# A change to a kernel

A Trainium2 kernel in raw Bass. Each change is traced through the code before it is run; then its result is given, and at the end why.

## The inputs

From the reference program:

~~~python
D_MODEL = 1024
BATCH = 1
SEQ = 512
DEPTH = 1
CHUNK = 64
N_MEM = 256
EPS = 1e-6
A_HEADS = 16
A_KV_HEADS = 2
A_HEAD_DIM = 64
A_GROUP = A_HEADS // A_KV_HEADS
WINDOW = 128
WIN_CHUNKS = WINDOW // CHUNK
KEY_SPAN = WIN_CHUNKS * CHUNK
REL_BUCKETS = 32
REL_MAX_DIST = WINDOW
X_HEADS = 4
X_HEAD_DIM = 128
POOL_WINDOWS = (2, 4, 8, 16)
POOL_GROUPS = len(POOL_WINDOWS)
POOL_GROUP_DIM = 128
POOL_WIDTH = POOL_GROUPS * POOL_GROUP_DIM
N_BRANCH = 3
D_FF = -(-8 * D_MODEL // 768) * 256
A_Q = A_HEADS * A_HEAD_DIM
A_KV = A_KV_HEADS * A_HEAD_DIM
X_Q = X_HEADS * X_HEAD_DIM
IN_COLS = A_Q + 2 * A_KV + X_Q + POOL_WIDTH + N_BRANCH * D_MODEL
kernel_name = "hybrid_swa_sink_pool_memxattn_block"
_drawn_inputs = setup_inputs
def setup_inputs(seed: int = 0) -> dict:
    key = jax.random.key(seed)
    ks = jax.random.split(key, 24)
    f32 = jnp.float32
    def nrm(k, shape, fan_in):
        return jax.random.normal(k, shape, f32) * (fan_in ** -0.5)
    def gain(k, shape):
        return jnp.ones(shape, f32) + 0.02 * jax.random.normal(k, shape, f32)
    L = DEPTH
    return {
        "x": jax.random.normal(ks[0], (BATCH, SEQ, D_MODEL), f32),
        "mem": jax.random.normal(ks[1], (BATCH, N_MEM, D_MODEL), f32),
        "norm_mix_pre": gain(ks[2], (L, D_MODEL)),
        "norm_mix_post": gain(ks[3], (L, D_MODEL)),
        "norm_mem": gain(ks[4], (L, D_MODEL)),
        "w_in": nrm(ks[5], (L, D_MODEL, IN_COLS), D_MODEL),
        "rel_bias": 0.1 * jax.random.normal(ks[6], (REL_BUCKETS, A_HEADS), f32),
        "attn_sinks": 0.5 * jax.random.normal(ks[7], (L, A_HEADS), f32),
        "w_mem_kv": nrm(ks[8], (L, D_MODEL, 2 * X_Q), D_MODEL),
        "w_pool_map": nrm(ks[9], (L, POOL_GROUPS, POOL_GROUP_DIM, POOL_GROUP_DIM), POOL_GROUP_DIM),
        "pool_scale": gain(ks[10], (L, POOL_WIDTH)),
        "w_branch_a": nrm(ks[11], (L, A_Q, D_MODEL), A_Q),
        "w_branch_x": nrm(ks[12], (L, X_Q, D_MODEL), X_Q),
        "w_branch_p": nrm(ks[13], (L, POOL_WIDTH, D_MODEL), POOL_WIDTH),
        "w_out": nrm(ks[14], (L, D_MODEL, D_MODEL), D_MODEL),
        "norm_ffn_pre": gain(ks[15], (L, D_MODEL)),
        "norm_ffn_post": gain(ks[16], (L, D_MODEL)),
        "w_ffn_gate": nrm(ks[17], (L, D_MODEL, D_FF), D_MODEL),
        "w_ffn_up": nrm(ks[18], (L, D_MODEL, D_FF), D_MODEL),
        "w_ffn_down": nrm(ks[19], (L, D_FF, D_MODEL), D_FF),
    }
def setup_inputs(seed=0):
    import zlib
    import numpy as np
    out = dict(_drawn_inputs(seed))
    spreads = {}
    factors = {'norm_mix_pre': 3.073,
     'norm_mix_post': 3.653,
     'norm_mem': 8.0,
     'rel_bias': 14.997,
     'attn_sinks': 64.0,
     'pool_scale': 9.841,
     'norm_ffn_pre': 3.447,
     'norm_ffn_post': 51.976}
    for name, (base, spread) in spreads.items():
        noise = np.random.default_rng([zlib.crc32(name.encode()), seed]).standard_normal(out[name].shape)
        drawn = base * np.exp(spread * noise) if base else spread * noise
        out[name] = __import__('jax').numpy.asarray(drawn.astype(out[name].dtype))
    for name, factor in factors.items():
        out[name] = (out[name] * factor).astype(out[name].dtype)
    return out
~~~

## The kernel

This version passes the check below. Parts that the changes do not touch are left out, as marked.

~~~python
import math
from contextlib import ExitStack
import numpy as np
import concourse.bass as bass
from concourse import mybir
F32 = mybir.dt.float32
F32R = mybir.dt.float32r
BF16 = mybir.dt.bfloat16
ALU = mybir.AluOpType
ACT = mybir.ActivationFunctionType
AX_X = mybir.AxisListType.X
P = 128
SEQ, D, N_MEM = 512, 1024, 256
TT, MT, KT = SEQ // P, N_MEM // P, D // P
CHUNK = 64
NC_ = SEQ // CHUNK
A_HEADS, HD, GROUPS = 16, 64, 2
KEYS = 2 * CHUNK
X_HEADS = 4
# ... lines 20 to 30 left out
PIN_COL = QX_COL + X_HEADS * P
GATE_COL = PIN_COL + 4 * P
A_UNITS = GROUPS * NC_ // 2
X_UNITS = X_HEADS
# ... lines 35 to 51 left out
    large = exact + (np.log(np.maximum(n, 1) / exact) / np.log(KEYS / exact) * (nb - exact)).astype(np.int32)
    ids = (rel > 0) * nb + np.where(n < exact, n, np.minimum(large, nb - 1))
    cuts = [0] + [i for i in range(1, len(ids)) if ids[i] != ids[i - 1]] + [len(ids)]
    return [(a, b, int(ids[a])) for a, b in zip(cuts, cuts[1:])]
def products():
# ... lines 57 to 63 stand in the diff
    steps += [[("pin", g)] for g in range(4)]
    def gates(jp):
        return [[("gate", 6 * jp + 2 * b + i)] for b in range(3) for i in range(2)]
    def merge(jp):
        a = [[("a", 2 * jp)], [("a", 2 * jp + 1)]]
        return a + [[("p", j), ("x", j)] for j in (2 * jp, 2 * jp + 1)]
    steps += gates(0) + gates(1)
    steps += merge(0) + gates(2) + merge(1) + gates(3) + merge(2) + merge(3)
    steps[MEM_SUM].append(("mem_sum", 0))
    steps[MEM_SUM + 2].append(("mem_scale", 0))
    first = steps.index([("pin", 0)])
    for g in range(4):
        steps[first + 3 + 2 * g].append(("map", g))
    n = len(steps)
    stream = [("step", s) for s in range(n)]
    for c, at in ((1, n - 2), (0, n - 6)):
        stream[at:at] = [("out", 2 * c), ("out", 2 * c + 1)]
    stream += [("out", k) for k in range(4, KT)]
    stream += [("ffn", e) for e in range(4)]
    stream += [("down", k) for k in range(FT)]
    return steps, stream
def encoder_block(nc, x, mem_t, g_mix_pre, g_mix_post, g_mem, w_in, rel_bias, sinks, w_mem_kv, w_pool_map,
                  pool_scale, w_branch_a, w_branch_x, w_branch_p, w_out, g_ffn_pre, g_ffn_post,
                  w_gate, w_up, w_down, out):
    steps, stream = plan()
    NS = len(steps)
    tiles = [t for s in steps for t in s]
    tile_no = {t: n for n, t in enumerate(tiles)}
    step_end = np.cumsum([len(s) for s in steps]).tolist()
    at_stream = {g: n for n, g in enumerate(stream)}
    UNIT0 = steps.index([("q", 5)])
    copied_kinds = ("mem", "k", "v", "q", "qx", "pin", "gate")
    copied_no, merged_no = {}, {}
    for t in tiles:
        d = copied_no if t[0] in copied_kinds else merged_no
        d[t] = len(d) + 1
    def ap(t, offset, pattern):
        return bass.AP(t.tensor, t.offset + offset, pattern)
    def row_bcast(v, n=D):
        return ap(v, 0, [[0, P], [1, n]])
    BASE = 16512
    def sb(name, kb, shape, dt=F32):
        return nc.alloc_sbuf_tensor_at(name, shape, dt, offset=BASE + int(kb * KB))
    raw = [sb(f"raw{i}", 8 * i, [P, 2, 1024]) for i in range(2)]
    narrow_at = [16, 24, 32, 196]
    w_hi = [sb(f"w_hi{i}", a, [P, 8, P], F32R) for i, a in enumerate(narrow_at)]
    w_lo = [sb(f"w_lo{i}", a + 4, [P, 8, P], F32R) for i, a in enumerate(narrow_at)]
    hT_hi, hT_lo = sb("hT_hi", 40, [P, KT, SEQ], F32R), sb("hT_lo", 56, [P, KT, SEQ], F32R)
    memT_hi, memT_lo = sb("memT_hi", 72, [P, KT, N_MEM], F32R), sb("memT_lo", 80, [P, KT, N_MEM], F32R)
    gates = sb("gates", 72, [P, 12, SEQ])
    k_dup = sb("k_dup", 96, [P, GROUPS, CHUNK + SEQ])
    v_c = sb("v_c", 100.5, [P, NC_, P])
    raw_early = sb("raw_early", 104.5, [P, 2, 1024])
    bias = sb("bias", 104.5, [P, GROUPS, 4, KEYS])
    mv = sb("mv", 108.5, [P, MT, X_HEADS, P])
# ... lines 119 to 121 left out
    mrg_hi, mrg_lo = sb("mrg_hi", 96, [P, KT, SEQ], F32R), sb("mrg_lo", 112, [P, KT, SEQ], F32R)
    oa_hi, oa_lo = sb("oa_hi", 128, [P, 8, SEQ], F32R), sb("oa_lo", 144, [P, 8, SEQ], F32R)
    x_in = sb("x_in", 128, [P, TT, D])
    memT_in = sb("memT_in", 144, [P, KT, N_MEM])
    square0 = sb("square0", 152, [P, D])
    mem_sq = sb("mem_sq", 160, [P, KT, N_MEM])
    diag = sb("diag", 168, [P, MT, P])
# ... lines 129 to 135 stand in the diff
    qx = sb("qx", 192, [P, X_HEADS, SEQ])
    mk = sb("mk", 200, [P, X_HEADS, N_MEM])
    mixed = [sb(f"mixed{i}", 192 + 2 * i, [P, SEQ]) for i in range(2)]
    part = sb("part", 200, [P, SEQ])
    out_at = [40, 48, 56, 64, 72, 80, 88, 196]
    wo_hi = [sb(f"wo_hi{k}", a, [P, D], F32R) for k, a in enumerate(out_at)]
    wo_lo = [sb(f"wo_lo{k}", a + 4, [P, D], F32R) for k, a in enumerate(out_at)]
    x1 = sb("x1", 128, [P, TT, D])
    g_post_b = sb("g_post_b", 144, [P, D])
    h2 = {}
    for i, b in enumerate(("B11", "B21", "B12", "B22")):
        h2[b] = [sb(f"{b}_{part}", 148 + 8 * i + 4 * m, [P, 4, 2 * P], F32R) for m, part in enumerate(("hi", "lo"))]
    for i, b in enumerate(("T1", "T2", "T3", "T4")):
        h2[b] = [sb(f"{b}_{part}", 40 + 8 * i + 4 * m, [P, 4, 2 * P], F32R) for m, part in enumerate(("hi", "lo"))]
    y = [sb(f"y{i}", 180 + 4 * i, [P, D]) for i in range(2)]
    g_ffn_pre_b = sb("g_ffn_pre_b", 188, [P, D])
    f = sb("f", 84, [P, FT, SEQ])
    plain = {b: sb(f"{b}_f32", 112 + 4 * i, [P, 4, 2 * P]) for i, b in enumerate(("B11", "B21", "B12", "B22"))}
    plain |= {b: sb(f"{b}_f32", 96 + 4 * i, [P, 4, 2 * P]) for i, b in enumerate(("T1", "T2", "T3", "T4"))}
    sums = [sb("sum_odd", 180, [P, 4, 2 * P]), sb("sum_even", 184, [P, 4, 2 * P])]
    op_at = [72, 76, 80, 16, 20, 24, 28]
    op_slot = [[sb(f"op{i}_{part}", a, [P, 4, 2 * P], F32R) for a, part in zip(at, ("hi", "lo"))]
               for i, at in enumerate(((72, 76), (80, 192), (16, 20), (24, 28)))]
    up_out, gate_out = sb("up_out", 32, [P, 2, SEQ]), sb("gate_out", 36, [P, 2, SEQ])
    kept = {u: sb(u, 196 + 2 * n, [P, 2, 2 * P]) for n, u in enumerate(("U1", "U2", "U3"))}
    y_post = [sb(f"y_post{i}", 32 + 4 * i, [P, D]) for i in range(2)]
# ... lines 162 to 171 left out
    ident = sb("ident", 206, [P, P])
# ... lines 173 to 186 left out
    rstd = small("rstd", [P, 20])
# ... lines 188 to 195 left out
    NORM_X, NORM_MIX, NORM_POST, NORM_MEM = 0, TT, 3 * TT, 4 * TT
    norm_parts = [1] * NORM_MIX + [2, 1] * TT + [2] * TT
    norm_part = [sum(norm_parts[:n]) for n in range(len(norm_parts))]
    with ExitStack() as ctx:
        pair = [ctx.enter_context(nc.psum_tensor(f"pair{i}", [P, 2, SEQ], F32)) for i in range(4)]
        def bk(i):
            return pair[i // 2][:, i % 2, :]
        def row_bank(t, h):
            return bk(2 * PAIR_OF[t] + h)
# ... lines 205 to 207 left out
        for n, t in enumerate(tiles):
            step = next(i for i, end in enumerate(step_end) if n < end)
            free = 3 if UNIT0 - 2 <= step <= UNIT0 + 2 * UNITS + 1 else 4
            last = {b: m for m, b in enumerate(bank_of)}
            b = min(range(free), key=lambda i: last.get(i, -1))
            bank_of.append(b)
            bank_before[n] = last.get(b)
        last_in_o_bank = max(n for n, b in enumerate(bank_of) if b == O_BANK and n < step_end[UNIT0])
        first_in_o_bank = min(n for n, b in enumerate(bank_of) if b == O_BANK and n >= step_end[UNIT0])
        def sem(name):
            return ctx.enter_context(nc.semaphore(name))
        raw_in = [sem(f"raw_in{i}") for i in range(2)]
        early_in = sem("early_in")
        mem_loaded = [sem(f"mem_loaded{i}") for i in range(2)]
        x_loaded = [sem(f"x_loaded{i}") for i in range(TT)]
        x_again = [sem(f"x_again{i}") for i in range(TT)]
        gain_loaded = {n: sem(f"gain_{n}") for n in ("mem", "pre", "post", "ffn_pre", "ffn_post")}
        rel_loaded, rel_built, rel_saved, bias_loaded = (sem(n) for n in ("rel_loaded", "rel_built", "rel_saved", "bias_loaded"))
        smalls_loaded = sem("smalls_loaded")
        consts_ready, pads_ready, warmed = sem("consts_ready"), sem("pads_ready"), sem("warmed")
        ones_ready = sem("ones_ready")
        pool_chain, vec_chain = sem("pool_chain"), sem("vec_chain")
        weights_hi, weights_split = sem("weights_hi"), sem("weights_split")
        half_in, half_hi, half_split = sem("half_in"), sem("half_hi"), sem("half_split")
        mem_hi_done, mem_split = sem("mem_hi_done"), sem("mem_split")
        mem_squared, mem_summed, mem_rstd_ready, diag_ready = (sem(n) for n in ("mem_squared", "mem_summed", "mem_rstd_ready", "diag_ready"))
        squares_summed, rstd_ready = sem("squares_summed"), sem("rstd_ready")
        rows_normed, rows_turned, turned_hi, turned_split = (sem(n) for n in ("rows_normed", "rows_turned", "turned_hi", "turned_split"))
# ... lines 236 to 241 stand in the diff
        out_full, rows_gained, x1_ready = sem("out_full"), sem("rows_gained"), sem("x1_ready")
        ffn_full, silu_ready, f_ready, f_hi_done, f_split = (sem(n) for n in ("ffn_full", "silu_ready", "f_ready", "f_hi_done", "f_split"))
        plain_ready, t_hi_done, t_split = sem("plain_ready"), sem("t_hi_done"), sem("t_split")
        block_in = {b: sem(f"{b}_in") for b in ("A11", "A12", "A21", "A22")}
        sums_ready = sem("sums_ready")
        ops_hi, ops_split, product_done = sem("ops_hi"), sem("ops_split"), sem("product_done")
        kept_ready, blocks_out, silu_done = sem("kept_ready"), sem("blocks_out"), sem("silu_done")
        down_used, down_full, result_ready, stored = (sem(n) for n in ("down_used", "down_full", "result_ready", "stored"))
# ... lines 250 to 254 left out
        def chunk_halves(first):
# ... lines 256 to 261 left out
            else:
                t, i = steps[n][0]
                if t == "p":
                    return [v[:, :, P * i:P * i + 2 * P] for v in (wp_v, wx_v)]
                if t == "mem":
# ... lines 267 to 269 left out
                elif t == "gate":
                    v, col = w_in_v, GATE_COL + D * (i % 6 // 2) + 2 * P * (i // 6)
# ... lines 272 to 276 left out
        def raw_view(s):
            r = raw_of(s // 2)
            if stream[s][0] in ("out", "down"):
                return r[:, s % 2, :]
            return r[:, :, :].rearrange("p a (k c) -> p (a k) c", c=2 * P)[:, :, P * (s % 2):P * (s % 2) + P]
        def split_at(s):
            kind, n = stream[s]
            if kind == "step":
                return w_hi[n % 3][:, :, :], w_lo[n % 3][:, :, :]
            if kind == "ffn":
                return w_hi[n % 4][:, :, :], w_lo[n % 4][:, :, :]
            if kind == "out":
                return wo_hi[n][:, :], wo_lo[n][:, :]
            return wd_hi[n % ND][:, :], wd_lo[n % ND][:, :]
# ... lines 291 to 297 stand in the diff
                eng.wait_ge(tile_full, len(tiles))
                eng.wait_ge(mrg_split, KT)
            elif kind == "ffn" and n < 3:
                eng.wait_ge(tile_full, len(tiles))
            elif kind == "ffn" and n == 3:
                eng.wait_ge(out_full, TT)
            elif kind == "down" and n < 2:
                if n == 0:
                    eng.wait_ge(ops_split, OPS * PAIRS)
                else:
                    eng.wait_ge(product_done, OPS * (PAIRS - 1) + 6)
            elif kind == "down" and n < ND:
                eng.wait_ge(product_done, OPS * (PAIRS - 1) + n - 1)
# ... lines 311 to 317 stand in the diff
            elif s % 2 == 0:
                eng.wait_ge(raw_in[s // 2 % 2], raw_count(s // 2))
            wait_split_free(eng, s)
            eng.activation(split_at(s)[0], raw_view(s), ACT.Copy).then_inc(weights_hi, 1)
        def split_lo(eng, s):
            eng.wait_ge(weights_hi, s + 1)
            hi, lo = split_at(s)
            eng.tensor_tensor(lo, raw_view(s), hi.bitcast(F32), ALU.subtract).then_inc(weights_split, 1)
        def stream_upto(step):
            return at_stream[("step", min(step + 2, NS - 1))] + 1
# ... lines 328 to 331 left out
        def unit_at(step, phase):
            u, r = divmod(step - UNIT0, 2)
            return u if r == phase and 0 <= u < UNITS else None
        def o_at(u, hi):
            kind, a, b = unit_of(u)
            if kind == "a":
                at = 2 * CHUNK * b
                v = (oa_hi if hi else oa_lo)[:, 4 * a:4 * a + 4, at:at + 2 * CHUNK]
                return v.rearrange("p j (c t) -> p c j t", c=2)
            return (ox_hi if hi else ox_lo)[:, a, :]
        def o_psum(u):
            v = bk(O_BANK)
            return v.rearrange("p (c j t) -> p c j t", c=2, j=4) if u < A_UNITS else v
        def turned_at(e, hi):
            return (hT_hi if hi else hT_lo)[:, e, :]
# ... lines 347 to 353 stand in the diff
            return raw[i][:, :, :].rearrange("p a (k c) -> p (a k) c", c=2 * P)
        def block_of(name):
            if name[0] == "S":
                return sums[(int(name[1]) + 1) % 2][:, :, :]
            k = 4 * (int(name[2]) - 1)
# ... lines 359 to 367 left out
        def h2_at(t, h, hi):
            return h2[f"B{h + 1}{t // 2 + 1}"][0 if hi else 1][:, :, P * (t % 2):P * (t % 2) + P]
        block = ctx.enter_context(nc.Block())
        @block.sync
        def _(sp):
            chunks = len(stream) // 2
            def load_half(c, h, signal):
                src, dst = chunk_halves(stream[2 * c])[h], raw_of(c)[:, h, :]
                if len(src.shape) == 3:
                    dst = dst.rearrange("p (k n) -> p k n", k=4)
                sp.dma_start(dst, src).then_inc(signal, 16)
            def load_chunk(c):
# ... lines 380 to 386 stand in the diff
            for h, signal in enumerate((half_in, raw_in[0])):
                sp.dma_start(memT_in[:, 4 * h:4 * h + 4, :], mem_t[:, 4 * h:4 * h + 4, :]).then_inc(mem_loaded[h], 16)
                load_half(0, h, signal)
            load_chunk(1)
# ... lines 391 to 405 left out
            for i in range(4 * GROUPS):
# ... lines 407 to 410 left out
                g, pr = divmod(i, 4)
# ... lines 412 to 418 left out
            sp.wait_ge(tile_full, len(tiles))
# ... lines 420 to 430 left out
            sp.wait_ge(weights_split, FFN0 + 2)
            load_block("A11", 1)
            load_block("A12", 1)
            sp.wait_ge(weights_split, FFN0 + 4)
# ... lines 435 to 447 left out
            for c in range(first_down, chunks):
# ... lines 449 to 452 left out
                else:
                    sp.wait_ge(weights_split, 2 * c - 2)
# ... lines 455 to 462 left out
        def _(pool):
            pool.memset(ident[:, :], 0.0).then_inc(pool_chain, 1)
            pool.memset(ones[:, :], 1.0).then_inc(ones_ready, 1)
            pool.memset(inv_d[:, :], 1.0 / D).then_inc(ones_ready, 1)
# ... lines 467 to 492 left out
            for m in range(MT):
                c = NORM_MEM + m
                pool.tensor_tensor(rstd[:, c:c + 1], meansq[:, c:c + 1], minus_half[:, :], ALU.pow).then_inc(mem_rstd_ready, 1)
            pool.wait_ge(rows_turned, E_V)
# ... lines 497 to 499 left out
            for g, w in enumerate(POOL_WINDOWS):
                src = pooled[g % 2]
                pool.wait_ge(tile_copied, copied_no[("pin", g)])
                if g >= 1:
                    pool.wait_ge(tile_full, tile_no[("map", g - 1)] + 1)
# ... lines 505 to 512 left out
                pool.tensor_tensor(diff[:, PAD:], diff[:, PAD:], src[:, PAD:], ALU.subtract).then_inc(pool_diff_ready, 1)
# ... lines 514 to 516 left out
            pool.wait_ge(rows_turned, E_V + 2 * TT)
            for t in (1, 2):
                pool.wait_ge(turned_split, E_V + 2 * t + 2)
# ... lines 520 to 528 left out
        def _(act):
# ... lines 530 to 538 left out
            def turn_hi(e):
                act.wait_ge(rows_turned, e + 1)
                act.activation(turned_at(e, True), bk(4 + e % 4), ACT.Copy, scale=g_pre_c[:, e:e + 1]).then_inc(turned_hi, 1)
            def probsT_copy(u):
                act.wait_ge(probs_turned, u + 1)
                act.activation(probs[:, :, :], turned[:, :, :].rearrange("p a (b k) -> p (a b) k", b=4), ACT.Copy)\
                   .then_inc(probsT_ready, 1)
            def exps(u):
# ... lines 547 to 553 left out
                else:
                    flat = probs[:, :, :].rearrange("p (t m) k -> p t (m k)", t=4)
                    for i in range(4):
                        at = N_MEM * (i % 2)
                        ins = act.activation(flat[:, i, :], scores[:, i // 2, at:at + N_MEM], ACT.Exp,
                                             bias=neg_max[:, i:i + 1], scale=X_SCALE, accum_out=row_sum[:, i:i + 1])
                    ins.then_inc(exps_done, 1)
            def o_hi(u):
                act.wait_ge(o_full, u + 1)
                act.activation(o_at(u, True), o_psum(u), ACT.Copy).then_inc(o_hi_done, 1)
            def take(t):
                kind, i = t
                n = tile_no[t]
# ... lines 567 to 573 stand in the diff
                    for g in range(GROUPS):
                        for half in range(2):
                            ins = act.activation(k_dup[64 * half:64 * half + 64, g, CHUNK:],
                                                 src[64 * g:64 * g + 64, :], ACT.Copy)
                    ins.then_inc(tile_copied, 1)
                elif kind == "v":
                    act.activation(vT[:, CHUNK:], src, ACT.Copy).then_inc(tile_copied, 1)
                elif kind == "q":
                    act.activation(q[:, i // 2, :, i % 2, :], src.rearrange("p (c t) -> p c t", c=NC_), ACT.Copy)\
                        .then_inc(tile_copied, 1)
                elif kind == "qx":
                    act.activation(qx[:, i, :], src, ACT.Copy).then_inc(tile_copied, 1)
                elif kind == "pin":
                    if i >= 2:
                        act.wait_ge(pool_diff_ready, i - 1)
                    act.wait_ge(rows_turned, E_V)
                    act.activation(pooled[i % 2][:, PAD:], src, ACT.Copy).then_inc(tile_copied, 1)
                elif kind == "gate":
                    if i >= 12:
                        act.wait_ge(mrg_split, 2 * (i // 6) - 2)
                    act.activation(gates[:, i % 12, :], src, ACT.Copy).then_inc(tile_copied, 1)
                elif kind == "map":
                    act.activation(op_hi[:, i, :], src, ACT.Copy, scale=scale_p[:, i:i + 1]).then_inc(map_hi_done, 1)
            def sigmoids(j):
                for b in range(3):
                    i = 6 * (j // 2) + 2 * b + j % 2
                    act.wait_ge(tile_copied, copied_no[("gate", i)])
                    v = gates[:, i % 12, :]
                    act.activation(v, v, ACT.Sigmoid).then_inc(sigmoid_ready, 1)
            def merged_hi(j):
                act.wait_ge(mixed_ready, j + 1)
                act.activation(mrg_hi[:, j, :], mixed[j % 2][:, :], ACT.Copy).then_inc(mrg_hi_done, 1)
# ... lines 606 to 609 left out
            act.wait_ge(gain_loaded["mem"], 16)
            for h, (loaded, n, done_hi) in enumerate(((half_in, 16, half_hi), (raw_in[0], 16, weights_hi))):
                act.wait_ge(mem_loaded[h], 16)
                for k in range(4 * h, 4 * h + 4):
                    act.activation(memT_hi[:, k, :], memT_in[:, k, :], ACT.Copy, scale=g_mem_c[:, k:k + 1])\
                       .then_inc(mem_hi_done, 1)
                act.wait_ge(loaded, n)
# ... lines 617 to 623 stand in the diff
                if s >= 2 and steps[s - 2][0][0] == "p":
                    merged_hi(steps[s - 2][0][1])
                if s - 1 == X_TURNS[-1]:
                    turned_x(1)
                while done < stream_upto(s):
                    split_hi(act, done)
                    done += 1
                if unit_at(s, 1) is not None:
                    probsT_copy(unit_at(s, 1))
                if s >= 1:
                    for t in steps[s - 1]:
                        if t in copied_no or t[0] == "map":
# ... lines 636 to 647 left out
                if steps[s][0][0] == "a":
                    sigmoids(steps[s][0][1])
            for j in (KT - 2, KT - 1):
                merged_hi(j)
            def h2_hi(t):
                for h in range(2):
                    act.wait_ge(rows_turned, E_V + 2 * t + h + 1)
# ... lines 655 to 671 left out
            def operand_hi(j, m):
# ... lines 673 to 677 left out
                act.activation(op_slot[m % 4][0][:, :, :], op_source(m), ACT.Copy).then_inc(ops_hi, 1)
            def t_hi(b, n):
                act.wait_ge(plain_ready, n)
                act.activation(h2[b][0][:, :, :], plain[b][:, :, :], ACT.Copy).then_inc(t_hi_done, 1)
            def plain_copy(t):
                act.wait_ge(out_full, TT)
                for h in range(2):
                    act.wait_ge(turned_split, E_V + 2 * t + h + 1)
                    act.activation(plain[f"B{h + 1}{t // 2 + 1}"][:, :, P * (t % 2):P * (t % 2) + P], as4(row_bank(t, h)),
                                   ACT.Copy).then_inc(plain_ready, 1)
            def keep(u):
                act.activation(kept[u][:, :, :], both("A"), ACT.Copy).then_inc(kept_ready, 1)
# ... lines 690 to 692 left out
            def down_f_hi(k):
# ... lines 694 to 698 left out
                act.activation(df_hi[k % NF][:, :], f[:, k, :], ACT.Copy).then_inc(f_hi_done, 1)
# ... lines 700 to 712 left out
            act.activation(gate_out[:, 0, :], bk(2), ACT.Silu).then_inc(silu_ready, 1)
            act.wait_ge(ffn_full, 4)
            act.activation(gate_out[:, 1, :], bk(3), ACT.Silu).then_inc(silu_ready, 1)
# ... lines 716 to 758 left out
        def _(dve):
# ... lines 760 to 764 left out
            def norm_rows(dst, src, n, gain):
                dve.wait_ge(rstd_ready, n + 1)
                dve.scalar_tensor_tensor(out=dst, in0=src, scalar=rstd[:, n:n + 1], in1=gain, op0=ALU.mult,
                                         op1=ALU.mult).then_inc(rows_normed, 1)
            def turn_lo(e):
                dve.wait_ge(turned_hi, e + 1)
                dve.scalar_tensor_tensor(out=turned_at(e, False), in0=bk(4 + e % 4), scalar=g_pre_c[:, e:e + 1],
                                         in1=turned_at(e, True).bitcast(F32), op0=ALU.mult, op1=ALU.subtract)\
                   .then_inc(turned_split, 1)
# ... lines 774 to 781 left out
            def maxima(u):
                kind, a, b = unit_of(u)
                dve.wait_ge(scores_full, u + 1)
                if kind == "a":
# ... lines 786 to 791 left out
                    for c in range(2):
                        dve.scalar_tensor_tensor(out=probs[:, 4 * c:4 * c + 4, :].rearrange("p (a b) k -> p a (b k)", a=2),
                                                 in0=scores[:, :, 2 * KEYS * c:2 * KEYS * c + 2 * KEYS], scalar=A_SCALE,
                                                 in1=bias[:, a, :, :].rearrange("p (a b) k -> p a (b k)", a=2),
                                                 op0=ALU.mult, op1=ALU.add).then_inc(scores_read, 1)
# ... lines 797 to 803 left out
                    dve.tensor_scalar(neg_max[:, :], row_max[:, :], -1.0, None, ALU.mult).then_inc(neg_max_ready, 1)
# ... lines 805 to 830 left out
            def merge(t):
# ... lines 832 to 835 left out
                dve.wait_ge(tile_full, n + 1)
# ... lines 837 to 839 left out
                dst = mixed[j % 2] if kind == "a" else part
                dve.tensor_tensor(dst[:, :], bk(bank_of[n]), gate, ALU.mult).then_inc(tile_merged, 1)
# ... lines 842 to 853 left out
            def mem_evicted(t):
# ... lines 855 to 857 left out
                dve.wait_ge(tile_full, n + 1)
                if kind == "mem_sum":
                    c = NORM_MEM
                    dve.tensor_scalar(meansq[:, c:c + MT], src[:, 0:MT], 1.0, EPS, ALU.mult, ALU.add).then_inc(tile_merged, 1)
                else:
                    dve.wait_ge(tile_copied, copied_no[("mem", X_HEADS - 1)])
                    scale = ap(src, 0, [list(src.ap[0]), [0, X_HEADS], [1, N_MEM]])
                    dve.tensor_tensor(mk[:, :, :], mk[:, :, :], scale, ALU.mult).then_inc(tile_merged, 1)
# ... lines 866 to 874 left out
            def mem_diagonal():
                for m in range(MT):
                    dve.wait_ge(mem_rstd_ready, m + 1)
                    dve.tensor_scalar(diag[:, m, :], ident[:, :], rstd[:, NORM_MEM + m:NORM_MEM + m + 1], None, ALU.mult)\
                       .then_inc(diag_ready, 1)
            dve.wait_ge(gain_loaded["mem"], 16)
            for h, (hi_done, signal) in enumerate(((half_hi, half_split), (weights_hi, weights_split))):
                for k in range(4 * h, 4 * h + 4):
                    dve.wait_ge(mem_hi_done, k + 1)
                    dve.scalar_tensor_tensor(out=memT_lo[:, k, :], in0=memT_in[:, k, :], scalar=g_mem_c[:, k:k + 1],
                                             in1=memT_hi[:, k, :].bitcast(F32), op0=ALU.mult, op1=ALU.subtract)\
                       .then_inc(mem_split, 1)
                ks = slice(4 * h, 4 * h + 4)
                for i in range(2):
                    dve.wait_ge(hi_done, i + 1)
# ... lines 890 to 896 stand in the diff
                if s >= 2 and steps[s - 2][0][0] == "p":
                    merged_lo(steps[s - 2][0][1])
                if unit_at(s, 0) is not None:
                    maxima(unit_at(s, 0))
                if unit_at(s, 1) is not None:
# ... lines 902 to 904 left out
                while done < stream_upto(s):
                    split_lo(dve, done)
                    done += 1
                for t in X_NORMS.get(s, ()):
                    dve.wait_ge(rstd_ready, NORM_X + t + 1)
                    dve.tensor_scalar(x_in[:, t, :], x_in[:, t, :], rstd[:, NORM_X + t:NORM_X + t + 1], None, ALU.mult)\
                       .then_inc(rows_normed, 1)
                if s >= 1:
                    for t in steps[s - 1]:
# ... lines 914 to 925 left out
                if s == 1:
                    dve.wait_ge(rel_loaded, 16)
                    ranges = bucket_ranges()
                    for n, (a, b, bucket) in enumerate(ranges):
                        ins = dve.tensor_copy(rel_row[:, a:b], relT[:, bucket:bucket + 1].to_broadcast([A_HEADS, b - a]))
                        if n == len(ranges) - 1:
                            ins = dve.memset(rel_row[:, b:192], 0.0)
                    ins.then_inc(rel_built, 1)
# ... lines 934 to 946 stand in the diff
                merged_lo(j)
            def gained(t, h, n, number, y=y):
                dve.wait_ge(squares_summed, norm_part[n] + h + 1)
                dve.tensor_tensor(y[t % 2][:, 512 * h:512 * h + 512], row_bank(t, h),
                                  g_post_b[:, 512 * h:512 * h + 512], ALU.mult).then_inc(rows_gained, 1)
                dve.wait_ge(rows_gained, number)
            def add_rows(t, n, lo, hi, y=y):
                return dve.scalar_tensor_tensor(out=x1[:, t, lo:hi], in0=y[t % 2][:, lo:hi], scalar=rstd[:, n:n + 1],
                                                in1=x1[:, t, lo:hi], op0=ALU.mult, op1=ALU.add)
            def h2_lo(t):
                for h in range(2):
                    dve.wait_ge(turned_hi, E_X + 2 * t + h + 1)
                    dve.tensor_tensor(h2_at(t, h, False), as4(row_bank(t, h)), h2_at(t, h, True).bitcast(F32),
                                      ALU.subtract).then_inc(turned_split, 1)
            while done < at_stream[("ffn", 0)]:
                split_lo(dve, done)
                done += 1
            dve.wait_ge(gain_loaded["post"], 16)
            dve.wait_ge(gain_loaded["ffn_pre"], 16)
            for t in range(TT):
# ... lines 967 to 969 left out
                if t >= 2:
                    dve.wait_ge(rows_turned, E_V + 2 * t - 2)
# ... lines 972 to 974 left out
                add_rows(t, NORM_MIX + 2 * t, 0, D).then_inc(x1_ready, 1)
# ... lines 976 to 979 left out
            def operand_lo(j, m):
                hi, lo = op_slot[m % 4]
                dve.wait_ge(ops_hi, op_number(j, m))
                dve.tensor_tensor(lo[:, :, :], op_source(m), hi[:, :, :].bitcast(F32), ALU.subtract).then_inc(ops_split, 1)
# ... lines 984 to 1000 left out
            def t_lo(b, number):
                hi, lo = h2[b]
                dve.wait_ge(t_hi_done, number)
                dve.tensor_tensor(lo[:, :, :], plain[b][:, :, :], hi[:, :, :].bitcast(F32), ALU.subtract).then_inc(t_split, 1)
            def first_f(i):
                dve.wait_ge(silu_ready, i + 1)
                dve.tensor_tensor(f[:, i, :], gate_out[:, i, :], bk(i), ALU.mult).then_inc(f_ready, 1)
# ... lines 1008 to 1010 left out
            def f_out(j):
                dve.wait_ge(silu_done, j)
                dve.tensor_tensor(f_pair(j), up_out[:, :, :], gate_out[:, :, :], ALU.mult).then_inc(f_ready, 2)
# ... lines 1014 to 1090 left out
        def _(pe):
            def three(dst, whi, wlo, xhi, xlo, first, last, swap=False, onto=False):
                pairs = [(whi, xhi), (whi, xlo), (wlo, xhi)]
                if swap:
                    pairs = [(xhi, whi), (xhi, wlo), (xlo, whi)]
                for n, (a, b) in enumerate(pairs):
                    ins = pe.matmul(dst, a, b, start=first and n == 0, stop=last and n == 2,
                                    skip_group_check=onto)
                return ins
            def turn_to(dst, src):
                for i in range(4):
                    ins = pe.transpose(dst[:, P * i:P * i + P], src[:, P * i:P * i + P], ident[:, :])
                ins.then_inc(rows_turned, 1)
            def turn_x(e):
                pe.wait_ge(rows_normed, TT)
                if e >= 4:
                    pe.wait_ge(turned_split, e - 3)
                for t in range(TT):
                    ins = pe.transpose(bk(4 + e % 4)[:, P * t:P * t + P], x_in[:, t, P * e:P * e + P], ident[:, :])
                ins.then_inc(rows_turned, 1)
            def tile(t, s, midway=None):
                kind, i = t
                n = tile_no[t]
                dst = bk(bank_of[n])
                if n == first_in_o_bank:
                    pe.wait_ge(o_split, UNITS)
                elif bank_before[n] is not None:
                    before = tiles[bank_before[n]]
                    if before in copied_no:
                        pe.wait_ge(tile_copied, copied_no[before])
                    else:
                        pe.wait_ge(tile_merged, merged_no[before])
                if kind == "map":
                    pe.wait_ge(pool_diff_ready, i + 1)
                    pe.matmul(dst, w_map[:, i, :], diff_at(i)[:, PAD:], start=True, stop=True).then_inc(tile_full, 1)
                    return
                if kind == "mem_sum":
                    pe.wait_ge(mem_summed, 1)
                    for m in range(MT):
                        ins = pe.matmul(dst[:, m:m + 1], mem_sq[:, 0, P * m:P * m + P], inv_d[:, :], start=True, stop=True)
                    ins.then_inc(tile_full, 1)
                    return
                if kind == "mem_scale":
                    pe.wait_ge(diag_ready, MT)
                    for m in range(MT):
                        ins = pe.matmul(dst[:, P * m:P * m + P], ones[:, :], diag[:, m, :], start=True, stop=True)
# ... lines 1137 to 1143 stand in the diff
                    xhi, xlo = {"a": (oa_hi, oa_lo), "p": (op_hi, op_lo), "x": (ox_hi, ox_lo)}[kind]
                else:
                    xhi, xlo = hT_hi, hT_lo
                if kind == "a":
                    pe.wait_ge(o_split, A_UNITS)
                if kind == "p":
                    pe.wait_ge(tile_merged, merged_no[("map", 3)])
                if kind == "x":
# ... lines 1152 to 1157 stand in the diff
                    ins = three(dst, whi[:, k, :], wlo[:, k, :], xhi[:, kx, :], xlo[:, kx, :],
                                k == ks[0], k == ks[-1])
                    if midway and k == ks[5 * len(ks) // 8 - 1]:
                        midway()
                ins.then_inc(tile_full, 1)
            def first_tiles():
                for h, signal in enumerate((half_split, weights_split)):
                    for i in range(2):
                        pe.wait_ge(signal, i + 1)
                        for k in range(4 * h, 4 * h + 4):
                            if i == 0:
                                pe.wait_ge(mem_split, k + 1)
                            ins = three(bk(i)[:, 0:N_MEM], w_hi[i][:, k, :], w_lo[i][:, k, :], memT_hi[:, k, :],
                                        memT_lo[:, k, :], k == 0, k == KT - 1)
                        if h == 1:
                            ins.then_inc(tile_full, 1)
            def unit_scores(u):
# ... lines 1175 to 1177 left out
                else:
                    pe.wait_ge(turned_split, E_V)
                if u > A_UNITS:
                    pe.wait_ge(exps_done, u)
                if kind == "a":
                    pe.wait_ge(tile_copied, copied_no[("q", 4 * a + 3)])
                    for n in range(8):
                        c, j, half = n // 4, n // 2 % 2, n % 2
                        pr, lo = 2 * half + j, 64 * half
# ... lines 1187 to 1190 left out
                else:
                    pe.wait_ge(tile_copied, copied_no[("qx", a)])
                    pe.wait_ge(tile_merged, merged_no[("mem_scale", 0)])
                    for i in range(4):
                        at = N_MEM * (i % 2)
                        ins = pe.matmul(scores[:, i // 2, at:at + N_MEM], qx[:, a, P * i:P * i + P], mk[:, a, :],
                                        start=True, stop=True)
                ins.then_inc(scores_full, 1)
            def unit_turn(u):
# ... lines 1200 to 1202 left out
                for i in range(8):
                    at = i if u < A_UNITS else 4 * (i % 2) + i // 2
                    ins = pe.transpose(turned[:, at // 4, P * (at % 4):P * (at % 4) + P], probs[:, i, :], ident[:, :])
                ins.then_inc(probs_turned, 1)
            def unit_out(u):
# ... lines 1208 to 1211 left out
                else:
                    pe.wait_ge(tile_copied, copied_no[tiles[last_in_o_bank]])
                if kind == "a":
                    for c in range(2):
                        for half in range(2):
                            i = 4 * c + 2 * half
                            ins = pe.matmul(bk(O_BANK)[64 * half:64 * half + 64, 2 * P * c:2 * P * c + 2 * P],
# ... lines 1219 to 1224 stand in the diff
                ins.then_inc(o_full, 1)
            def warm_up(n, bank):
                for _ in range(n):
                    pe.transpose(bk(bank)[:, 0:P], ident[:, :], ident[:, :])
# ... lines 1229 to 1232 left out
            for s in range(2, NS):
# ... lines 1234 to 1238 left out
                for t in steps[s]:
                    tile(t, s, midway)
                    midway = None
                if s in X_TURNS:
                    b = X_TURNS.index(s)
                    for e in range(4 * b, 4 * b + 4):
# ... lines 1245 to 1256 stand in the diff
                        for i in range(4):
                            c = 4 * half + i
                            ins = pe.transpose(bk(4 + e % 4)[:, P * i:P * i + P], vT[:, CHUNK * c:CHUNK * c + P], ident[:, :])
                        ins.then_inc(rows_turned, 1)
# ... lines 1261 to 1264 left out
            for t in range(TT):
                if t == 1:
                    pe.wait_ge(tile_merged, merged_no[tiles[-1]])
                for k in range(KT):
                    if t == 0:
                        pe.wait_ge(weights_split, at_stream[("out", k)] + 1)
                        pe.wait_ge(mrg_split, k + 1)
                    for h in range(2):
                        ins = three(row_bank(t, h), wo_hi[k][:, 512 * h:512 * h + 512], wo_lo[k][:, 512 * h:512 * h + 512],
                                    mrg_hi[:, k, P * t:P * t + P], mrg_lo[:, k, P * t:P * t + P],
                                    k == 0, k == KT - 1, swap=True)
# ... lines 1276 to 1278 left out
            def ffn_part(e, half):
                for k in range(KT):
                    xhi, xlo = h2[f"B{k // 4 + 1}{half + 1}"]
                    ins = three(bk(e)[:, 2 * P * half:2 * P * half + 2 * P], w_hi[e][:, k, :], w_lo[e][:, k, :],
                                xhi[:, k % 4, :], xlo[:, k % 4, :], k == 0, k == KT - 1)
                return ins
            for i in range(4):
                if i == 3:
                    turn_h2(TT - 1)
                pe.wait_ge(weights_split, FFN0 + i + 1)
                pe.wait_ge(turned_split, E_V + (4 if i < 2 else 6))
                ffn_part(i, 0)
            pe.wait_ge(turned_split, E_V + 8)
# ... lines 1292 to 1334 left out
            for k in range(FT - TAIL):
                pe.wait_ge(weights_split, at_stream[("down", k)] + 1)
# ... lines 1337 to 1344 left out
            for t in range(TT):
                for h in range(2):
                    for k in range(FT - TAIL, FT):
                        if t == 0 and h == 0:
                            pe.wait_ge(weights_split, at_stream[("down", k)] + 1)
# ... lines 1350 to 1381 left out
~~~

## The check

Each version is built for the chip and then run in the instruction-level simulator with its race detector on. The run must end, and the outputs must be finite and agree with the reference within bounds. A version can fail by a data race, a semaphore race, a deadlock, NaN or inf, wrong values, a read of memory that it has not written, or a refusal by the build. The simulator fills memory that was never written with NaN and refuses most reads of bytes that still belong to an earlier tile. The race detector takes semaphore waits and drains, with what follows from them, as order. Queue order serves between TensorE's matmuls and transposes, except in the row-tile case below; on another engine it does not order a compute instruction's write after an earlier compute instruction's read, whatever the distance. It also counts as data races, when nothing orders them, two engines on one PSUM bank and 32-partition quadrant, reads included; two matmuls from different row tiles of one tiling mode into one bank and quadrant; and two Pool instructions in which different Q7 cores both read or both write the same 16 partitions, the cores being counted from each operand's start partition. A wait on an engine's compute instruction covers its earlier compute instructions. Most reads of SBUF or PSUM bytes last written under another tensor's name are refused, padding included.

## Change 1, to the kernel above

~~~diff
--- before.py
+++ after.py
@@ -57,7 +57,7 @@
     return [("P1", "A11", "B11", "A"), ("P2", "A12", "B21", "B"), ("P6", "S2", "T2", "A"), ("P5", "S1", "T1", "C"),
             ("P7", "S3", "T3", "A"), ("P4", "A22", "T4", "D"), ("P3", "S4", "B22", "C")]
 def plan():
-    steps = [[("mem", h)] for h in (4, 5, 6, 7, 0, 1, 2, 3)]
+    steps = [[("mem", h)] for h in range(8)]
     steps += [[("k", 0)], [("v", 0)]]
     steps += [[("q", j)] for j in range(8)]
     steps += [[("qx", h)] for h in range(X_HEADS)]
@@ -129,7 +129,8 @@
     q = sb("q", 160, [P, 4, NC_, 2, CHUNK])
     ox_hi, ox_lo = sb("ox_hi", 160, [P, 4, SEQ], F32R), sb("ox_lo", 168, [P, 4, SEQ], F32R)
     op_hi, op_lo = sb("op_hi", 176, [P, 4, SEQ], F32R), sb("op_lo", 184, [P, 4, SEQ], F32R)
-    mvT = sb("mvT", 176, [P, X_HEADS, N_MEM])
+    mv_raw = sb("mv_raw", 176, [P, MT, X_HEADS, P])
+    w_pair = [sb(f"w_pair{i}", a, [P, 2, 2 * D], F32R) for i, a in enumerate(narrow_at[:2])]
     rel_row = sb("rel_row", 180, [A_HEADS, 192])
     bias_back = sb("bias_back", 184, [P, GROUPS, 4, KEYS])
     relT = sb("relT", 181, [A_HEADS, REL_BUCKETS])
@@ -236,6 +237,7 @@
         tile_full, tile_copied, tile_merged = sem("tile_full"), sem("tile_copied"), sem("tile_merged")
         scores_full, scores_read, neg_max_ready, exps_done = (sem(n) for n in ("scores_full", "scores_read", "neg_max_ready", "exps_done"))
         probs_ready, probs_turned, probsT_ready = (sem(n) for n in ("probs_ready", "probs_turned", "probsT_ready"))
+        mv_ready = sem("mv_ready")
         o_full, o_hi_done, o_split = sem("o_full"), sem("o_hi_done"), sem("o_split")
         pool_diff_ready, map_hi_done = sem("pool_diff_ready"), sem("map_hi_done")
         sigmoid_ready, mixed_ready, mrg_hi_done, mrg_split = (sem(n) for n in ("sigmoid_ready", "mixed_ready", "mrg_hi_done", "mrg_split"))
@@ -291,7 +293,7 @@
         def wait_split_free(eng, s):
             kind, n = stream[s]
             if kind == "step" and n >= 3:
-                eng.wait_ge(tile_full, step_end[n - 3])
+                eng.wait_ge(tile_full, step_end[n - 3 + (n - 3 in MV_FIRST)])
             elif kind == "out" and n < 4:
                 eng.wait_ge(tile_full, tile_no[("gate", 23)] + 1)
             elif kind == "out":
@@ -311,7 +313,7 @@
             elif kind == "down":
                 eng.wait_ge(down_used, n - ND + 1)
         def raw_count(c):
-            return 32 * (c // 2 + 1) - (0 if c % 2 else 16 if c == 0 else 48)
+            return 32 * (c // 2 + 1) - (16 if c < 2 or c % 2 else 48)
         def split_hi(eng, s):
             if s == 4:
                 eng.wait_ge(early_in, 32)
@@ -347,7 +349,8 @@
         def as4(v):
             return v.rearrange("p (j q) -> p j q", j=4)
         E_X = KT
-        E_MV, E_V = E_X + 2, E_X + 4
+        E_MV, E_V = E_X, E_X + 2
+        MV_FIRST = (4, 6)
         FFN0 = at_stream[("ffn", 0)]
         UP, GATE = FFN0 // 2 % 2, 1 - FFN0 // 2 % 2
         def whole_chunk(i):
@@ -380,7 +383,7 @@
                 if c >= 3:
                     sp.wait_ge(weights_split, 2 if c == 4 else 2 * c - 2)
                 for h in range(2):
-                    load_half(c, h, early_in if c == 2 else raw_in[c % 2])
+                    load_half(c, h, early_in if c == 2 else half_in if c == 1 and h == 0 else raw_in[c % 2])
             def load_x(t):
                 sp.dma_start(x_in[:, t, :], x[P * t:P * t + P, :]).then_inc(x_loaded[t], 16)
             sp.dma_start(g_mem_c[:, :], g_mem).then_inc(gain_loaded["mem"], 16)
@@ -567,7 +570,8 @@
                 src = bk(bank_of[n])
                 act.wait_ge(tile_full, n + 1)
                 if kind == "mem":
-                    dst = mk[:, i, :] if i < X_HEADS else mvT[:, i - X_HEADS, :]
+                    c, m = divmod(i - X_HEADS, 2)
+                    dst = mk[:, i, :] if i < X_HEADS else mv_raw[:, m, 2 * c:2 * c + 2, :].rearrange("p h d -> p (h d)")
                     act.activation(dst, src[:, 0:N_MEM], ACT.Copy).then_inc(tile_copied, 1)
                 elif kind == "k":
                     act.wait_ge(pads_ready, 2)
@@ -617,7 +621,11 @@
                 ks = slice(4 * h, 4 * h + 4)
                 for i in range(2):
                     act.activation(split_at(i)[0][:, ks, :], raw_view(i)[:, ks, :], ACT.Copy).then_inc(done_hi, 1)
-            done = 2
+            act.wait_ge(half_in, 32)
+            act.activation(split_at(2)[0][:, 0:4, :], raw_view(2)[:, 0:4, :], ACT.Copy).then_inc(half_hi, 1)
+            act.wait_ge(raw_in[1], 16)
+            act.activation(split_at(2)[0][:, 4:8, :], raw_view(2)[:, 4:8, :], ACT.Copy).then_inc(weights_hi, 1)
+            done = 3
             for s in range(NS):
                 if unit_at(s - 2, 0) is not None:
                     o_hi(unit_at(s - 2, 0))
@@ -890,7 +898,12 @@
                     hi, lo = split_at(i)
                     dve.tensor_tensor(lo[:, ks, :], raw_view(i)[:, ks, :], hi[:, ks, :].bitcast(F32), ALU.subtract)\
                        .then_inc(signal, 1)
-            done = 2
+            hi, lo = split_at(2)
+            for ks, hi_done, n, signal in ((slice(0, 4), half_hi, 3, half_split), (slice(4, 8), weights_hi, 3, weights_split)):
+                dve.wait_ge(hi_done, n)
+                dve.tensor_tensor(lo[:, ks, :], raw_view(2)[:, ks, :], hi[:, ks, :].bitcast(F32), ALU.subtract)\
+                   .then_inc(signal, 1)
+            done = 3
             for s in range(NS):
                 if unit_at(s - 2, 0) is not None:
                     o_lo(unit_at(s - 2, 0))
@@ -934,13 +947,13 @@
                 if s == 11:
                     for e in range(E_X, E_V):
                         dve.wait_ge(rows_turned, e + 1)
-                        if e < E_MV:
-                            c = NORM_MEM + e - E_X
-                            ins = dve.tensor_scalar(mv[:, e - E_X, :, :], as4(bk(4 + e % 4)), rstd[:, c:c + 1], None,
-                                                    ALU.mult)
-                        else:
-                            ins = dve.tensor_copy(v_c[:, 4 * (e - E_MV):4 * (e - E_MV) + 4, :], as4(bk(4 + e % 4)))
-                        ins.then_inc(turned_split, 1)
+                        dve.tensor_copy(v_c[:, 4 * (e - E_MV):4 * (e - E_MV) + 4, :], as4(bk(4 + e % 4)))\
+                           .then_inc(turned_split, 1)
+                    dve.wait_ge(tile_copied, copied_no[("mem", 7)])
+                    for m in range(MT):
+                        c = NORM_MEM + m
+                        dve.tensor_scalar(mv[:, m, :, :], mv_raw[:, m, :, :], rstd[:, c:c + 1], None, ALU.mult)\
+                           .then_inc(mv_ready, 1)
             for t in steps[NS - 1]:
                 merge(t)
             for j in (KT - 2, KT - 1):
@@ -1137,7 +1150,20 @@
                     ins.then_inc(tile_full, 1)
                     return
                 whi, wlo = w_hi[s % 3], w_lo[s % 3]
-                pe.wait_ge(weights_split, at_stream[("step", s)] + 1)
+                if s == 2:
+                    pe.wait_ge(half_split, 3)
+                else:
+                    pe.wait_ge(weights_split, at_stream[("step", s)] + 1)
+                if kind == "mem" and i >= X_HEADS:
+                    m = i % 2
+                    pe.wait_ge(weights_split, at_stream[("step", s - m)] + 2)
+                    w = w_pair[(s - m) % 3]
+                    for k in range(KT):
+                        ins = three(dst[:, 0:2 * P], w[:, :, P * k:P * k + P], w[:, :, D + P * k:D + P * k + P],
+                                    memT_hi[:, k, P * m:P * m + P], memT_lo[:, k, P * m:P * m + P],
+                                    k == 0, k == KT - 1, swap=True)
+                    ins.then_inc(tile_full, 1)
+                    return
                 if kind == "mem":
                     xhi, xlo, dst = memT_hi, memT_lo, dst[:, 0:N_MEM]
                 elif kind in ("a", "p", "x"):
@@ -1152,6 +1178,8 @@
                     pe.wait_ge(o_split, UNITS)
                 ks = {"p": range(4), "x": range(4, 8)}.get(kind, range(8))
                 for k in ks:
+                    if s == 2 and k == 4:
+                        pe.wait_ge(weights_split, 3)
                     kx = k - 4 if kind == "x" else k
                     if kind == "k":
                         pe.wait_ge(turned_split, k + 1)
@@ -1219,6 +1247,7 @@
                                             v_c[:, 2 * b + c, 64 * a:64 * a + 64], probs[:, i:i + 2, :],
                                             start=True, stop=True)
                 else:
+                    pe.wait_ge(mv_ready, MT)
                     for m in range(MT):
                         ins = pe.matmul(bk(O_BANK), mv[:, m, a, :], probs[:, 4 * m:4 * m + 4, :],
                                         start=(m == 0), stop=(m == MT - 1))
@@ -1245,12 +1274,6 @@
                         turn_x(e)
                 if s == 10:
                     pe.wait_ge(tile_copied, copied_no[("v", 0)])
-                    for m in range(MT):
-                        e = E_X + m
-                        pe.wait_ge(turned_split, e - 3)
-                        for h in range(X_HEADS):
-                            ins = pe.transpose(bk(4 + e % 4)[:, P * h:P * h + P], mvT[:, h, P * m:P * m + P], ident[:, :])
-                        ins.then_inc(rows_turned, 1)
                     for half in range(2):
                         e = E_MV + half
                         pe.wait_ge(turned_split, e - 3)
~~~

### Trace

1. Hunks, in order.
   - `plan`: mem steps become 0..7 in index order.
   - Buffers: `mvT` goes; `mv_raw` (176, 8 KB) and `w_pair` (two 16 KB tensors at 16 and 24) come.
   - `mv_ready`: new semaphore.
   - `wait_split_free`: a later release after steps 4 and 6.
   - `raw_count`: c=1 now counts 16.
   - `E_MV`, `E_V`: lowered by 2; `MV_FIRST = (4, 6)`.
   - `load_chunk`: half 0 of chunk 1 signals `half_in`.
   - `take`: mem 4..7 go to `mv_raw`.
   - ACT and DVE split step 2 in halves.
   - DVE s==11: `v_c` copies, then `mv` scaled from `mv_raw`.
   - PE `tile`: half wait for s==2, and a paired path through `w_pair`.
   - `unit_out`: waits `mv_ready`.
   - PE s==10: the mvT transposes go.

2. Slots and release. Steps 4,5 use slots 1,2 and steps 6,7 use slots 0,1. `w_pair[(s - m) % 3]` gives index 1 (24..40 KB: slots 1,2) and index 0 (16..32 KB: slots 0,1). Does a later split overwrite a slot still read? Step 7 (slot 1) waits `step_end[4 + 1]`, step 8 (slot 2) waits `step_end[5]`, step 9 (slot 0) waits `step_end[7]`, step 10 waits `step_end[7]`. Each covers the last paired reader.

3. Can those later waits deadlock? `stream_upto(s)` makes ACT split step 7 in trip s=5, before it copies tile 4. Tile 5 must be full. It needs splits 4 and 5, made in trips 2 and 3, and a bank among four, so a tile about four back, already copied. Step 9 is split in trip 7 and needs tiles 6 and 7; splits 6 and 7 were made in trips 4 and 5. `mem_sum` and `mem_scale` come later, so the displaced tiles are tiles 2 and 3, copied in trips 3 and 4. No cycle appears in the printed lines.

4. Paired matmul shapes. `w[:, :, P * k:P * k + P]` is [128, 2, 128] with outer step 2048 words: the hi parts of the two slots, 4 KB apart from their lo parts. With `swap=True` the stationary is `memT_hi` [128, 128] and the moving has 256 columns. Output is [128 tokens, 256 columns], 1 KB in one bank. Slot A of the pair holds heads 2c, slot B heads 2c+1. For i=4..7, `divmod(i - 4, 2)` gives (c,m) = (0,0),(0,1),(1,0),(1,1). `mv_raw[:, m, 2c:2c+2, :]` matches tokens by m and heads by c. The arithmetic is right.

5. `raw_count` for chunk 1. `raw_in[1]` gets 16 from chunk 1, then 32 from chunk 3. For c=3, 32*2 - 16 = 48; for c=1, 16; for c=0, 16; for c=4, 96 - 48 = 48, which is 16 + 32. Totals agree.

6. `half_in`. Before, it had one DMA: half 0 of chunk 0, +16. Now half 0 of chunk 1 adds +16 as well. Is anything between the two? On the sync queue: `load_half(0, 0, half_in)`, memT half 1, `load_half(0, 1, raw_in[0])`, then `load_chunk(1)`. Inside `load_chunk` the only printed wait is guarded by `if c >= 3`. Both DMAs are therefore in flight at once on `half_in`.

7. The waits on it: ACT's loop `((half_in, 16, half_hi), ...)` does `act.wait_ge(loaded, n)` with n=16, then reads `raw_view(0)` and `raw_view(1)`, chunk 0's half 0. Later it waits `half_in` 32. Can the 16 be met by increments other than chunk 0's? The Trainium skill page "DMA: Bandwidth & Descriptors" says that up to 16 engines post +1 each as they finish independently, that nothing orders DMAs across the engines, and that with two DMAs in flight on one semaphore an intermediate wait can pass before the first has fully landed. For example, 10 posts of chunk 0 and 6 of chunk 1 meet 16. Being on one queue does not order their completion. The wait at 16 is thus ambiguous, and the read of `raw[0]` loses its cover. The 32 wait is sound, since it needs both.

8. Contrast with neighbours: `mem_loaded[h]`, `raw_in[0]` for chunk 0 half 1 and `early_in` (waited only at 32) never wait part-way among DMAs in flight. `raw_in[0]` for chunk 4 is issued only after `weights_split` 2, which follows chunk 0's use. The new sharing has no such order.

9. `w_pair` under its own name. Who writes it? No printed line writes `w_pair`; the splits write through `split_at`, that is `w_hi[n % 3]` and `w_lo[n % 3]`. Step 4's matmul reads `w_pair[1]`, whose bytes were last written under `w_hi1`, `w_lo1`, `w_hi2`, `w_lo2`. The check refuses most reads of bytes last written under another tensor's name. This is a second fault, met at PE step 4, well after ACT's first wait.

10. Split of step 2. ACT's `half_hi` reaches 3 and `weights_hi` 3; DVE waits 3 on each, then raises `half_split` to 3 and `weights_split` to 3. PE waits `half_split` 3 for k<4 and `weights_split` 3 at k==4. ACT and DVE then set `done = 3`. Counts stay in line.

11. `mv` and v. DVE at s==11 waits `tile_copied` for mem 7, and `rstd` comes through `mem_diagonal`'s earlier waits on `mem_rstd_ready`, though its call site is left out. `v_c` uses events 8 and 9, banks 4 and 5, and PE waits `turned_split` 5 and 6 for those banks. `mv_ready` reaches 2 = MT before the x units use `mv`. The `mv_raw` region 176..184 overlaps `rel_row` and `relT` at 180..184: `mv_raw` m=1 begins at 180. `relT` is read at s == 1 by DVE, and `mvT` spanned the same bytes, but mem 4 and 5 are now written in later steps 4 and 5. The save of `rel_row` stands in lines left out, so that order stays undecided.

12. Forecast. Two faults stand: the shared `half_in` with ACT's wait at 16, and the foreign-name read through `w_pair`. The first is met at ACT's opening wait, before any tile; the second only at step 4. The expected first failure is a semaphore race on `half_in`, with the refused `w_pair` read as the next candidate.

Verdict before the run: it fails with a semaphore race (chance of passing: 4 in 100).

### Result

The version failed with a semaphore race.

~~~text
SemaphoreRace: Activation (I-669) waits for semaphore $131 half_in >= 16, which can be met by SP (I-225) (incremented it to 16) and also by SP (I-228) (incremented it to 32): on hardware the wait may pass after either.
~~~

## Trying a fix

Steps 6 and 7 found this: Activation (I-669) is ACT's wait for `half_in` 16; SP's I-225 and I-228 are the two loads. A separate count is needed. Step 9's foreign-name read is mended by giving the splits and pair reads one tensor, `w_all`.

~~~diff
--- before.py
+++ after.py
@@ -107,6 +107,9 @@
     raw = [sb(f"raw{i}", 8 * i, [P, 2, 1024]) for i in range(2)]
     narrow_at = [16, 24, 32, 196]
-    w_hi = [sb(f"w_hi{i}", a, [P, 8, P], F32R) for i, a in enumerate(narrow_at)]
-    w_lo = [sb(f"w_lo{i}", a + 4, [P, 8, P], F32R) for i, a in enumerate(narrow_at)]
+    w_all = sb("w_all", narrow_at[0], [P, 3, 2 * D], F32R)
+    w_hi = [w_all[:, i, 0:D].rearrange("p (k c) -> p k c", k=8) for i in range(3)]
+    w_lo = [w_all[:, i, D:2 * D].rearrange("p (k c) -> p k c", k=8) for i in range(3)]
+    w_hi.append(sb("w_hi3", narrow_at[3], [P, 8, P], F32R))
+    w_lo.append(sb("w_lo3", narrow_at[3] + 4, [P, 8, P], F32R))
     hT_hi, hT_lo = sb("hT_hi", 40, [P, KT, SEQ], F32R), sb("hT_lo", 56, [P, KT, SEQ], F32R)
     memT_hi, memT_lo = sb("memT_hi", 72, [P, KT, N_MEM], F32R), sb("memT_lo", 80, [P, KT, N_MEM], F32R)
@@ -131,5 +134,5 @@
     op_hi, op_lo = sb("op_hi", 176, [P, 4, SEQ], F32R), sb("op_lo", 184, [P, 4, SEQ], F32R)
     mv_raw = sb("mv_raw", 176, [P, MT, X_HEADS, P])
-    w_pair = [sb(f"w_pair{i}", a, [P, 2, 2 * D], F32R) for i, a in enumerate(narrow_at[:2])]
+    w_pair = [w_all[:, i:i + 2, :] for i in range(2)]
     rel_row = sb("rel_row", 180, [A_HEADS, 192])
     bias_back = sb("bias_back", 184, [P, GROUPS, 4, KEYS])
@@ -231,4 +234,5 @@
         weights_hi, weights_split = sem("weights_hi"), sem("weights_split")
         half_in, half_hi, half_split = sem("half_in"), sem("half_hi"), sem("half_split")
+        next_half_in = sem("next_half_in")
         mem_hi_done, mem_split = sem("mem_hi_done"), sem("mem_split")
         mem_squared, mem_summed, mem_rstd_ready, diag_ready = (sem(n) for n in ("mem_squared", "mem_summed", "mem_rstd_ready", "diag_ready"))
@@ -384,5 +388,5 @@
                     sp.wait_ge(weights_split, 2 if c == 4 else 2 * c - 2)
                 for h in range(2):
-                    load_half(c, h, early_in if c == 2 else half_in if c == 1 and h == 0 else raw_in[c % 2])
+                    load_half(c, h, early_in if c == 2 else next_half_in if c == 1 and h == 0 else raw_in[c % 2])
             def load_x(t):
                 sp.dma_start(x_in[:, t, :], x[P * t:P * t + P, :]).then_inc(x_loaded[t], 16)
@@ -622,5 +626,5 @@
                 for i in range(2):
                     act.activation(split_at(i)[0][:, ks, :], raw_view(i)[:, ks, :], ACT.Copy).then_inc(done_hi, 1)
-            act.wait_ge(half_in, 32)
+            act.wait_ge(next_half_in, 16)
             act.activation(split_at(2)[0][:, 0:4, :], raw_view(2)[:, 0:4, :], ACT.Copy).then_inc(half_hi, 1)
             act.wait_ge(raw_in[1], 16)
~~~

Each of the two semaphores now receives one DMA of 16, so neither wait of 16 can be met by another load. `w_all` covers 16 to 40 KB, the bytes of the three slots, so no space is added, and pair reads find their own tensor's name. The new risks are left-out lines that need `w_hi` as a tensor rather than a view, and a fault in the later split releases. Both seem less likely than a pass. Chance of passing: 84 in 100.

The patched version passed the check.

The run confirms that the patched version passes as a whole; it was not run on a chip. The patch cures the fault: chunk 1's first half has its own count, no wait is added between the two loads, and they may still overlap. It gives up no part of the change, at the price of one more semaphore. No run tested the `w_all` hunks alone, so the pass does not show that `w_pair` would have been refused.

## Why change 1 failed

The rule comes from the Trainium skill's DMA page: up to 16 engines post +1 independently, so posts of a later DMA can fill an earlier one's count.

Before the change `half_in` counted one DMA, `load_half(0, 0, half_in)`, so 16 meant that it had landed. With two in flight, a chip could give wrong values: ACT could split stale bytes of `raw[0]`.

The trace in hindsight. The forecast was right. Steps 6 and 7 decided it.

Step 1's "176, 8 KB" is false: 2 × 4 × 128 × 4 bytes is 4 KB. Step 11's "`mv_raw` region 176..184 overlaps `rel_row` and `relT`" and "m=1 begins at 180" are false: it spans 176 to 180, m=1 begins at 178, and those tensors start at 180 and 181. Its doubt about the save of `rel_row` falls away.

Step 12's "ACT's opening wait" is false: `gain_loaded["mem"]` and `mem_loaded[0]` are waited first.

Step 4's head order rests on left-out source columns. Step 9's `w_pair` read was tested by neither run: the first run reported only the semaphore race, and in the patched version the splits of slots 0 to 2 and the paired matmul both use `w_all`.

To carry over. When a change routes another DMA to an existing semaphore, check every wait below the new total: if both DMAs can be in flight together, the lower wait can pass before either has landed in full.
